# A change to a kernel

A Trainium2 kernel in Tile. Each change is traced through the code before it is run; then its result is given, and at the end why.

## The inputs

From the reference program:

~~~python
D_MODEL = 2048
BATCH = 1
SEQ = 512
DEPTH = 1
DEC_BATCH = 8
DEC_SEQ = 4
PAST_LEN = 2048
PAGE_SIZE = 128
N_META = 16
WINDOW = 128
BLOCK = 128
A_HEADS = 16
A_KV_HEADS = 4
A_GROUP = A_HEADS // A_KV_HEADS
A_HEAD_DIM = 64
A_ROT_DIM = A_HEAD_DIM // 4
A_ROPE_THETA = 500000.0
A_WIDTH = A_HEADS * A_HEAD_DIM
A_KV_WIDTH = A_KV_HEADS * A_HEAD_DIM
R_HEADS = 8
R_KEY_DIM = 128
R_VAL_DIM = 256
R_QK_WIDTH = R_HEADS * R_KEY_DIM
R_V_WIDTH = R_HEADS * R_VAL_DIM
R_ROPE_THETA = 10000.0
R_CHUNK = 128
EPS = 1e-6
GN_EPS = 1e-5
NEG_INF = -1e30
SPLITS = (A_WIDTH, A_KV_WIDTH, A_KV_WIDTH, A_WIDTH, R_QK_WIDTH, R_QK_WIDTH, R_V_WIDTH, R_V_WIDTH, D_MODEL, D_MODEL)
SPLIT_POINTS = tuple(int(s) for s in np.cumsum(SPLITS)[:-1])
IN_WIDTH = sum(SPLITS)
kernel_name = "hybrid_swa_sink_retention_meta_step"
_first_inputs = setup_inputs
_narrow_inputs = setup_inputs
~~~

The reference program's inputs, by name, type and shape:

~~~text
x_prompt: float32 [1, 512, 2048]
x_sample: float32 [8, 4, 2048]
cache_win_k: float32 [1, 8, 128, 4, 64]
cache_win_v: float32 [1, 8, 128, 4, 64]
state_ret: float32 [1, 8, 8, 128, 256]
meta_tokens: float32 [16, 2048]
norm_gain: float32 [1, 2048]
w_in: float32 [1, 2048, 12800]
q_norm_gain: float32 [1, 64]
k_norm_gain: float32 [1, 64]
attn_sinks: float32 [1, 16]
ret_gn_gain: float32 [1, 2048]
ret_gn_bias: float32 [1, 2048]
w_branch_attn: float32 [1, 1024, 2048]
w_branch_ret: float32 [1, 2048, 2048]
w_out: float32 [1, 2048, 2048]
~~~

## The kernel

This version passes the check below. Parts that the changes do not touch are left out, as marked.

~~~python
from contextlib import ExitStack
import numpy as np
import concourse.bass as bass
import concourse.tile as tile
from concourse import mybir
from concourse._compat import with_exitstack
F32 = mybir.dt.float32
F32R = mybir.dt.float32r
AF = mybir.ActivationFunctionType
ALU = mybir.AluOpType
AX = mybir.AxisListType
P = 128
D = 2048
NK = 16
SEQ = 512
NS = 32
NM = 16
TF = 560
TC = 544
NEG = -1e30
RH = 8
LG = np.log(1.0 - np.exp(np.linspace(np.log(1.0 / 32), np.log(1.0 / 512), RH))).astype(np.float32)
C_QA, C_KA, C_VA, C_ZA = 0, 1024, 1280, 1536
C_QR, C_KR, C_VR, C_ZR, C_GA, C_GR = 2560, 3584, 4608, 6656, 8704, 10752
def rope_angles(pos, rot, theta):
    half = rot // 2
    arg = np.float32(-np.log(theta) * 2.0) * np.arange(half, dtype=np.float32) / np.float32(rot)
    inv = np.exp(arg.astype(np.float64))
    ang = pos.astype(np.float32)[:, None] * inv.astype(np.float32)[None, :]
    a = ang.astype(np.float64)
    return np.cos(a).astype(np.float32), np.sin(a).astype(np.float32)
def shape_tables():
# ... lines 33 to 35 left out
    pos = np.concatenate([16 + np.arange(SEQ), 2048 + np.tile(np.arange(4), 8), np.arange(NM)])
# ... lines 37 to 77 left out
        for t1 in range(4):
# ... lines 79 to 90 left out
TABLES = shape_tables()
@with_exitstack
def hybrid_step(ctx: ExitStack, tc: tile.TileContext, A, O):
    nc = tc.nc
    NSLOT = 50
    NLATE = 27
    NRAW = 6
    NSPL = 6
    W_AHEAD = 3
    NACT = 4
    LAG = 2
    D2, D3, D4, DQ = 2, 4, 3, 5
    ctx.enter_context(tc.manual_schedule())
    const = ctx.enter_context(tc.tile_pool(name="const", bufs=1))
    slotp = ctx.enter_context(tc.tile_pool(name="slotp", bufs=NSLOT))
    spl = ctx.enter_context(tc.tile_pool(name="spl", bufs=NSPL))
    k4 = ctx.enter_context(tc.tile_pool(name="k4", bufs=NRAW))
    sm = ctx.enter_context(tc.tile_pool(name="sm", bufs=3))
    dram = ctx.enter_context(tc.tile_pool(name="dram", bufs=1, space=bass.MemoryType.DRAM))
    st_setup, st_att, st_ret = ExitStack(), ExitStack(), ExitStack()
    pmain = ctx.enter_context(tc.tile_pool(name="pmain", bufs=2, space=bass.MemoryType.PSUM))
    psetup = st_setup.enter_context(tc.tile_pool(name="psetup", bufs=4, space=bass.MemoryType.PSUM))
    att = st_att.enter_context(tc.tile_pool(name="att", bufs=1))
    pools = {}
    def slot(dt=F32, name="slot"):
        return slotp.tile([P, TF], dt, tag="slot", name=name)
    def t4(dt=F32, name="t4"):
        return k4.tile([P, 1024], dt, tag="k4", name=name)
    def psb(name="psb"):
        return pools["side"].tile([P, 512], F32, tag="ps", name=name)
    def psmain(name="pm"):
        return pmain.tile([P, 2, 512], F32, tag="pm", name=name)
    def cst(shape, name, src=None, dt=F32):
        t = const.tile(shape, dt, name=name)
        if src is not None:
            nc.sync.dma_start(t, src)
        return t
    def tr(out, in_, n=P):
        nc.tensor.transpose(out, in_, ident[:n, :n])
    def split(hi, lo, src, eng=nc.vector):
        nc.scalar.activation(out=hi, in_=src, func=AF.Copy)
        eng.tensor_tensor(out=lo, in0=src, in1=hi.bitcast(F32), op=ALU.subtract)
    def r3(ap, n):
        return ap.rearrange("p (a n) -> p a n", n=n)
    a_scr = dram.tile([8, P, TC], F32, name="a_scr")
    m_scr = dram.tile([NK, P, TC], F32, name="m_scr")
    g_scr = dram.tile([NK, P, TC], F32, name="g_scr")
    r_scr = dram.tile([NK, P, TC], F32, name="r_scr")
    s_scr = dram.tile([NK, P, TC], F32, name="s_scr")
# ... lines 140 to 144 left out
    xp = A["x_prompt"][0].rearrange("(i p) d -> i p d", p=P)
    def load_x(i, cs=range(4)):
        for c in cs:
            t = slot(name="xin")
            nc.sync.dma_start(t[:, :512], xp[i][:, c * 512:c * 512 + 512])
            xparts[i].append(t[:, :512])
    ident = const.tile([P, P], F32, name="ident")
    gains_r = const.tile([48, P], F32, name="gains_r")
    def load_ext():
        xparts[4] = []
        for c in range(2):
            t = t4(name="xext")
            cs = slice(c * 1024, c * 1024 + 1024)
            nc.sync.dma_start(t[0:NS], A["x_sample"].rearrange("b t d -> (b t) d")[:, cs])
            nc.sync.dma_start(t[NS:48], A["meta_tokens"][:, cs])
            xparts[4] += [t[:48, :512], t[:48, 512:1024]]
    def rsqrt(out, in_, scale, eps, n):
        p = in_.shape[0]
        nc.vector.tensor_scalar(out=out, in0=in_, scalar1=scale, scalar2=eps, op0=ALU.mult, op1=ALU.add)
        nc.gpsimd.tensor_tensor(out=out, in0=out, in1=nhalf[:p, :n], op=ALU.pow)
    gains = cst([P, 48], "gains")
    xrs = cst([P, 5], "xrs")
    def sq(i, c):
        n = P if i < 4 else 48
        junk = att.tile([P, 512], F32, name="xjunk", bufs=2)
        x = xparts[i][c]
        if c % 2 == 0:
            nc.scalar.activation(out=junk[:n, :512], in_=x, func=AF.Square, accum_out=ss[:n, i, c:c + 1])
        else:
            nc.vector.scalar_tensor_tensor(out=junk[:n, :512], in0=x, scalar=1.0, in1=x, op0=ALU.mult,
                                           op1=ALU.mult, accum_out=ss[:n, i, c:c + 1])
    def norm(i):
        n = P if i < 4 else 48
        r = xrs[:, i:i + 1]
        nc.vector.tensor_reduce(out=r, in_=ss[:, i], axis=AX.X, op=ALU.add)
        rsqrt(r, r, 1.0 / D, 1e-6, 1)
        for c in range(4):
            x = xparts[i][c]
            if c == 3:
                nc.scalar.activation(out=x, in_=x, func=AF.Copy, scale=r[:n])
            else:
                nc.vector.tensor_scalar(out=x, in0=x, scalar1=r[:n], scalar2=None, op0=ALU.mult)
    XH, XL = [], []
    def make_x(k, half):
# ... lines 189 to 191 left out
        px = psetup.tile([P, 512], F32, tag="px", name="px")
        c0, c1 = (0, 256) if half == 0 else (256, TF)
# ... lines 194 to 202 left out
    def start(j0, j1):
        load_x(0)
        nc.sync.dma_start(ident, A["c_ident"])
        for i, nm in enumerate(("norm_gain", "ret_gn_gain", "ret_gn_bias")):
            nc.sync.dma_start(gains_r[16 * i:16 * i + 16], A[nm].rearrange("o (k p) -> (o k) p", p=P))
        load_x(1)
        run_load(j0, 0)
        run_load(j0, 1)
        run_load(j1, 0)
        load_x(2)
        load_ext()
        load_x(3)
        run_load(j1, 1)
        for t, src in late_loads:
            nc.sync.dma_start(t, src)
        pg = psetup.tile([P, 512], F32, tag="px", name="pg")
        tr(pg[:, :48], gains_r, 48)
        nc.vector.tensor_copy(gains, pg[:, :48])
        for i in range(2):
            for c in range(4):
                sq(i, c)
            norm(i)
        for j in (j0, j1):
            j.cuts = ((0, 256), (256, TF))
        for k in range(3):
            make_x(k, 0)
        run_split(j0, 0)
        plan = {2: "20 21", 4: "22 23", 6: "n2", 9: "40 41", 10: "42 43", 11: "n4", 14: "30 31", 15: "32 33"}
        for k in range(NK):
            if k + 3 < NK:
                make_x(k + 3, 0)
            if k >= LAG:
                run_mm(j0, k - LAG, (0,))
            for o in plan.get(k, "").split():
                if o[0] == "n":
                    norm(int(o[1]))
                else:
                    sq(int(o[0]), int(o[1]))
            if k in (1, 5, 8):
                run_split(j0, {1: 1, 5: 2, 8: 3}[k])
            if k in (11, 13):
                run_split(j1, {11: 0, 13: 1}[k])
        norm(3)
        for k in range(NK - LAG, NK):
            run_mm(j0, k, (0,))
        for k in range(3):
            make_x(k, 1)
        j1.ahead = 8
        for k in range(j1.ahead):
            run_mm(j1, k, (0,))
        for k in range(NK):
            run_mm(j0, k, (1,))
            if k + 3 < NK:
                make_x(k + 3, 1)
            if k in (8, 13):
                run_split(j1, {8: 2, 13: 3}[k])
        st_setup.close()
        pools["side"] = ctx.enter_context(tc.tile_pool(name="pside", bufs=4, space=bass.MemoryType.PSUM))
        j0.evac(None)
    late_loads = []
    def lcst(shape, name, src, pool=const):
        t = pool.tile(shape, F32, name=name)
        late_loads.append((t, src))
        return t
# ... lines 267 to 269 left out
    qkg = att.tile([P, 2, 1, 64], F32, name="qkg")
# ... lines 271 to 273 left out
    sinkr = att.tile([P, 1], F32, name="sinkr")
    sel = lcst([16, P], "sel", A["c_sel"], pool=att)
    sinkc = lcst([16, 1], "sinkc", A["attn_sinks"].rearrange("o h -> h o"), pool=att)
    class Job:
        def __init__(self, w, c0, nk, rhs, n, evac, pre=None, need=None, kdone=None):
            self.w, self.c0, self.nk, self.rhs, self.n, self.evac = w, c0, nk, rhs, n, evac
            self.pre, self.need, self.kdone, self.cuts, self.ahead = pre, need, kdone, None, 0
            self.ps, self.raw = None, None
            self.nsteps = nk // 4
    class Pair:
        STEPS = ((1, 0, True), (6, 1, True), (5, 2, True), (7, 1, False), (2, 0, False), (4, 1, False), (3, 2, False))
        nsteps = 7
        count = [0]
        def __init__(self, w, c0, nk, rhs, n, evac, pre=None, need=None, func=AF.Copy):
            self.w, self.c0, self.nk, self.rhs, self.n, self.evac = w, c0, nk, rhs, n, evac
            self.pre, self.need, self.func = pre, need, func
            self.raw, self.wsp = {}, {}
            self.y, self.got = None, 0
    pair_banks = []
    borrowed = [3]
    def pair_load(job, q):
        f, k = ((0, 0), (1, 0), (1, 1), (0, 1))[q]
        kh = job.nk // 2
        t = t4(name="wraw")
        wv = job.w[k * kh * P:(k + 1) * kh * P, job.c0 + f * P:job.c0 + f * P + P].rearrange("(k p) c -> p k c", p=P)
        nc.sync.dma_start(r3(t[:, :kh * P], P), wv)
        job.raw[q] = t[:, :kh * P]
        job.got += 1
    def wsum(out, a, b):
        nc.vector.tensor_tensor(out=out, in0=a, in1=b, op=ALU.add)
    def pair_sum(job, s):
        n = job.nk // 2 * P
        r = job.raw
        if s == 0:
            r["x"] = t4(name="wsum")[:, :n]
            wsum(r["x"], r[0], r[1])
        elif s == 1:
            wsum(r[0], r["x"], r[2])
        elif s == 2:
            wsum(r[1], r[1], r[2])
        elif s == 3:
            wsum(r[0], r[0], r[3])
    def pair_split(job, s):
        n = job.nk // 2 * P
        r = job.raw
        if s == 0:
            pair_sum(job, 0)
        src = r[0] if s < 2 else r.pop({2: 1, 3: "x", 4: 3, 5: 2, 6: 0}[s])
        hi, lo = (spl.tile([P, 1024], F32R, tag="spl", name="wspl")[:, :n] for _ in range(2))
        split(hi, lo, src)
        job.wsp[s] = r3(hi, P), r3(lo, P)
        pair_sum(job, s + 1)
    def pair_step(job, s):
        if s == 0:
            if not pair_banks:
                pair_banks.extend(psb(f"pp{i}") for i in range(4))
            c = 3 * Pair.count[0]
            Pair.count[0] += 1
            job.ps = [pair_banks[(c + i) % 4][:, :job.n] for i in range(3)]
            job.y = job.pre()
        n = job.n
        form, bank, fresh = Pair.STEPS[s]
        wh, wl = job.wsp.pop(s)
        kh = job.nk // 2
        seq = [(wh, k, q) for k in range(kh) for q in range(2)] + [(wl, k, 0) for k in range(kh)]
        for i, (w, k, q) in enumerate(seq):
            nc.tensor.matmul(job.ps[bank], w[:, k], job.rhs(form, k)[q], start=fresh and i == 0,
                             stop=i == len(seq) - 1, skip_group_check=True)
            if i % 6 == 5:
                clock[0] += 1
                side_step()
        a, b, d = job.ps
        (y0a, y0b), (y1a, y1b) = ((y[:, :n], y[:, n:2 * n]) for y in job.y)
        if s == 0:
            nc.scalar.activation(out=y1a, in_=a, func=AF.Copy)
        elif s == 1:
            nc.vector.tensor_tensor(out=y0b, in0=b, in1=y1a, op=ALU.add)
        elif s == 3:
            nc.vector.tensor_tensor(out=y1b, in0=b, in1=y1a, op=ALU.add)
            nc.vector.scalar_tensor_tensor(out=y1b, in0=d, scalar=-1.0, in1=y1b, op0=ALU.mult, op1=ALU.subtract)
        elif s == 4:
            nc.scalar.activation(out=y0a, in_=a, func=job.func)
        elif s == 5:
            nc.vector.scalar_tensor_tensor(out=y1a, in0=b, scalar=-1.0, in1=y1a, op0=ALU.mult, op1=ALU.subtract)
        elif s == 6:
            nc.vector.tensor_tensor(out=y0b, in0=d, in1=y0b, op=ALU.add)
        job.evac(s)
    def run_load(job, hf):
        if isinstance(job, Pair):
            return pair_load(job, hf)
        if hf == 0:
            job.raw, job.wsp = job.raw or {}, {}
        raw = t4(name="wraw")
        nk, n = (2, 512) if job in outs else (8, P)
        wv = job.w[hf * nk * P:(hf + 1) * nk * P, job.c0:job.c0 + n].rearrange("(k p) c -> p k c", p=P)
        nc.sync.dma_start(r3(raw, n), wv)
        job.raw[hf] = raw
    def run_split(job, s, eng=nc.vector):
        if isinstance(job, Pair):
            return pair_split(job, s)
        if s == 0 and job.pre:
            job.pre()
        if job in outs:
            src = r3(job.raw[s // 2], 512)[:, s % 2]
            if s % 2:
                hi, lo = (late(F32R, "wspl")[:, :512] for _ in range(2))
            else:
                wt = spl.tile([P, 2, 512], F32R, tag="spl", name="wspl")
                hi, lo = wt[:, 0], wt[:, 1]
        else:
            src = r3(job.raw[s // 2], P)[:, 4 * (s % 2):4 * (s % 2) + 4]
            wt = spl.tile([P, 2, 4, P], F32R, tag="spl", name="wspl")
            hi, lo = wt[:, 0], wt[:, 1]
        split(hi, lo, src, eng)
        job.wsp[s] = hi, lo
        if s % 2 == 1 and job not in outs:
            job.raw.pop(s // 2)
    def run_mm(job, k, hs=(0, 1)):
        if k == 0 and not job.ps:
            job.ps = psmain("pproj")
        ps = job.ps
        cuts = job.cuts or ((0, job.n), (job.n, 2 * job.n))
        wh, wl = (w[:, k % 4] for w in job.wsp[k // 4])
        xh, xl = job.rhs(k)
        st, en = k == 0, k == job.nk - 1
        for w, x, a, e in ((wh, xh, st, False), (wh, xl, False, False), (wl, xh, False, en)):
            for h in hs:
                c0, c1 = cuts[h]
                nc.tensor.matmul(ps[:, h, :c1 - c0], w, x[:, c0:c1], start=a, stop=e)
    outs = []
    waiting, active = [], []
    clock = [0]
    def side_add(gen, delay=2):
        waiting.append([gen, clock[0] + delay])
    def side_step(nact=NACT, force=False):
        while waiting and len(active) < nact:
            active.append(waiting.pop(0))
        best = None
        for e in list(active):
            if e[1] <= clock[0] or force:
                if best is None or e[1] < best[1]:
                    best = e
                if not force:
                    break
        if best is None:
            return bool(active)
        try:
            d = next(best[0])
            best[1] = clock[0] + (d or 2)
        except StopIteration:
            active.remove(best)
        return True
    def side_drain(cond=lambda: False):
        while not cond() and (active or waiting):
            side_step(force=True)
    def run_jobs(jobs):
        steps = [(j, s) for j in jobs + outs for s in range(j.nsteps)]
        loads = [(j, h) for j in jobs + outs for h in range(4 if isinstance(j, Pair) else j.nsteps // 2)]
        start(jobs[0], jobs[1])
        loaded, done_ = 4, 8
        def held(job, s):
            return 2 if isinstance(job, Pair) else (s + 1) % 2 if job in outs else 1
        def lacking(job, s):
            return isinstance(job, Pair) and job.got < (3 if s < 2 else 4)
        def load_more():
            nonlocal loaded
            while loaded < len(loads):
                job = loads[loaded][0]
                live = sum(len(j.raw) for j in seen if j.raw)
                if isinstance(job, Pair) or job in outs:
                    spare = any(isinstance(j, Pair) and j.raw and not j.begun for j in seen + [job])
                    if live + spare >= NRAW - borrowed[0]:
                        return
                elif live >= 3:
                    return
                if job not in seen:
                    job.begun = False
                    job.raw = {}
                    seen.append(job)
                run_load(*loads[loaded])
                loaded += 1
        seen = [jobs[0], jobs[1]]
        for i, (j, s) in enumerate(steps):
            if i < 4:
                continue
            while done_ <= min(i + W_AHEAD, len(steps) - 1):
# ... lines 460 to 467 left out
                run_split(*steps[done_])
                steps[done_][0].begun = True
                done_ += 1
                load_more()
            seen[:] = [q for q in seen if q.raw or not getattr(q, "begun", True)]
            if isinstance(j, Pair):
                if s == 0 and j.need:
                    side_drain(j.need)
                pair_step(j, s)
                continue
            if j in outs:
                out_step(j, s)
                continue
            if s == 0 and j.need:
                side_drain(j.need)
            for k in range(4 * s, 4 * s + 4):
                run_mm(j, k, (1,) if k < j.ahead else (0, 1))
                if j.kdone:
                    j.kdone(k)
                if k == j.nk - 1:
                    j.evac(r3ps(j))
# ... lines 489 to 492 left out
    def r3ps(job):
        return job.ps[:, :, :job.n]
    def xr(k):
        return XH[k], XL[k]
    def evac_copy(ps, dst, n):
        nc.scalar.activation(out=r3(dst[:, :2 * n], n), in_=ps, func=AF.Copy)
    KH, KL = [None] * 4, [None] * 4
    done = {}
    rt = {}
    kxT = att.tile([P, 2, 48], F32, name="kxT")
    V4 = att.tile([P, 1024], F32, name="v4a")
    V4v = r3(V4, 256)
    vx = att.tile([48, 256], F32, name="vx")
    vz = att.tile([P, 4, 2, 64], F32, name="vz")
    nc.gpsimd.memset(vz, 0.0)
    vms = att.tile([P, 4, P], F32R, name="vms")
    qz = att.tile([P, 1024], F32, name="qz")
    qzv = qz.rearrange("p (b g c) -> p b g c", b=8, g=4)
    nc.gpsimd.memset(qz, 0.0)
    szs = att.tile([P, 8, 32], F32, name="szs")
    def to_tokens(raw, next_):
        kt = att.tile([P, 5, P], F32, tag="kt", name="kt", bufs=2)
        pa, pb = psb("pta"), psb("ptb")
        for i in range(4):
            tr(pa[:, i * P:i * P + P], raw[:, i * P:i * P + P])
        w = next_
        tr(pb[:w, :P], raw[:, SEQ:SEQ + w])
        nc.gpsimd.memset(kt[:, 4], 1.0)
        nc.scalar.activation(out=kt[:, 0:4], in_=r3(pa, P), func=AF.Copy)
        nc.vector.tensor_copy(kt[:w, 4], pb[:w, :P])
        return kt
    def norm_rope(kt, which):
        kv = kt.rearrange("p a (h d) -> p (a h) d", d=64)
        k4d = kt.rearrange("p a (h d) -> p a h d", d=64)
        sq = att.tile([P, 10, 64], F32, tag="sq", name="sq", bufs=1)
        nc.scalar.activation(out=sq, in_=kv, func=AF.Square)
        rs = sm.tile([P, 10, 1], F32, name="rs")
# ... lines 530 to 535 left out
        t1 = att.tile([P, 5, 2, 16], F32, name="rt1")
        t2 = att.tile([P, 5, 2, 16], F32, name="rt2")
# ... lines 538 to 543 left out
    def k_side(n, raw):
# ... lines 545 to 557 left out
        for j in range(2):
            kh, kl = (att.tile([P, TF], F32R, tag="kk", name=q, bufs=8) for q in ("kh", "kl"))
# ... lines 560 to 570 left out
        for b in range(8):
            nc.sync.dma_start(O["win_k_sample"][0, b, 124:128, 2 * n:2 * n + 2, :],
                         kt[4 * b:4 * b + 4, 4].rearrange("p (h d) -> p h d", d=64))
    def v_side(n, raw):
        pa, pb = psb("pva"), psb("pvb")
        for i in range(4):
# ... lines 577 to 579 left out
        cs = slice(n * P, n * P + P)
# ... lines 581 to 594 left out
    def pair_side(i, raw, get_sz):
# ... lines 596 to 604 left out
        Q = []
# ... lines 606 to 619 left out
        for blk in range(4):
            side_add(block_side(i, blk, Q, st, get_sz))
    def block_side(i, blk, Q, st, get_sz):
        g = i // 2
        nkeys = 272 if blk else 144
        c0 = 144 * (blk - 1) if blk else 0
# ... lines 626 to 629 left out
        mx = sm.tile([P, 2], F32, name="mx")
        sums = sm.tile([P, 2], F32, name="sums")
# ... lines 632 to 640 left out
        nmx = sm.tile([P, 2], F32, name="nmx")
        es = sm.tile([P, 2], F32, name="es")
# ... lines 643 to 654 left out
        pc = sm.tile([P, 4, 2, NM], F32, tag="s512", name="pc", bufs=9)
# ... lines 656 to 662 left out
        PT = slot(name="PT")
# ... lines 664 to 672 left out
        for src, rh in ((V4v[:, max(blk - 1, 0), gs], 0), (V4v[:, blk, gs], P)):
# ... lines 674 to 682 left out
        ms = st["ms"][:, blk * P:blk * P + P]
# ... lines 684 to 690 left out
        nc.tensor.matmul(po, vms[:, g], st["ms"][:, :512], start=False, stop=True, skip_group_check=True)
# ... lines 692 to 696 left out
    def sample_load(b2):
        t, m = att.tile([P, 1024], F32, name="kvc", bufs=2), slot(name="smk")
        tv = t.rearrange("p (s b d) -> p s b d", s=2, b=2)
        for q, nm in enumerate(("k", "v")):
            nc.sync.dma_start(tv[:, q], A["cache_win_" + nm][0, 2 * b2:2 * b2 + 2].rearrange("b p h d -> p b (h d)"))
        mv = r3(m[:, :352], 176)
        nc.sync.dma_start(mv, A["c_smask"][2 * b2:2 * b2 + 2].rearrange("b p n -> p b n"))
        return tv[:, 0], tv[:, 1], mv
    smp = []
    def sample_work(bb, st):
        for b in range(bb, 8, 2):
# ... lines 708 to 720 left out
            mx = sm.tile([P, 1], F32, name="smx")
            sums = sm.tile([P, 1], F32, name="ssum")
            nmx = sm.tile([P, 1], F32, name="snmx")
            es = sm.tile([P, 1], F32, name="ses")
# ... lines 725 to 737 left out
            PT = slot(name="sPT")
# ... lines 739 to 752 left out
    def sample_side():
# ... lines 754 to 773 left out
        oas = att.tile([P, 8, 8, 4], F32, tag="oas", name="oas", bufs=1)
# ... lines 775 to 790 left out
        pools["ret"] = st_ret.enter_context(tc.tile_pool(name="ret", bufs=1))
        for i in range(2):
            rt["qp", i] = pools["ret"].tile([P, 4, 32], F32, name=f"qpad{i}")
            rt["qd", i] = pools["ret"].tile([P, 2, 4, 32], F32, name=f"qpd{i}")
            nc.gpsimd.memset(rt["qp", i], 0.0)
            nc.gpsimd.memset(rt["qd", i], 0.0)
        for i in range(3):
            rt["rep", i] = pools["ret"].tile([P, P], F32, name=f"rep{i}")
            nc.gpsimd.memset(rt["rep", i], 0.0)
        done["ret"] = True
    def copy_windows():
        for nm in ("k", "v"):
            nc.sync.dma_start(O[f"win_{nm}_sample"][0, :, 0:124], A[f"cache_win_{nm}"][0, :, 4:128])
    w_in = A["w_in"][0]
    def job_raw(c0, n, after):
        def ev(ps):
            t = slot(name="raw")
            if job.cuts:
                for h, (a, b) in enumerate(job.cuts):
                    nc.scalar.activation(out=t[:, a:b], in_=job.ps[:, h, :b - a], func=AF.Copy)
            else:
                evac_copy(ps, t, n)
            side_add(after(t), 3)
        job = Job(w_in, c0, NK, xr, n, ev)
        return job
    szt = {}
    def job_act(c0, func, store):
        def ev(ps):
            t = slot(name="sz")
            nc.scalar.activation(out=r3(t[:, :TC], 272), in_=ps, func=func)
            store(t)
        return Job(w_in, c0, NK, xr, 272, ev)
    jobs = []
# ... lines 824 to 827 left out
    def mark(fn):
        jobs[-1].evac = (lambda e: (lambda ps: (e(ps), fn())))(jobs[-1].evac)
# ... lines 830 to 835 left out
    def load_rope():
        rt["c"], rt["s"] = slot(name="rcos"), slot(name="rsin")
        nc.sync.dma_start(rt["c"][:, :TF], A["c_rcos"])
        nc.sync.dma_start(rt["s"][:, :TF], A["c_rsin"])
    mark(load_rope)
    def job_rope(c0, n, store):
        def ev(ps):
            o, t = slot(name="rot"), slot(name="rtmp")
            c, s = r3(rt["c"][:, :2 * n], n), r3(rt["s"][:, :2 * n], n)
            ov, tv = r3(o[:, :2 * n], n), r3(t[:, :2 * n], n)
            nc.vector.tensor_tensor(out=ov, in0=ps, in1=c, op=ALU.mult)
            nc.vector.tensor_tensor(out=tv[0:64], in0=ps[64:128], in1=s[64:128], op=ALU.mult)
            nc.vector.tensor_tensor(out=tv[64:128], in0=ps[0:64], in1=s[0:64], op=ALU.mult)
            nc.gpsimd.tensor_tensor(out=o[:, :2 * n], in0=o[:, :2 * n], in1=t[:, :2 * n], op=ALU.add)
            store(o)
        return Job(w_in, c0, NK, xr, n, ev)
    def ret_side(h, R):
# ... lines 853 to 857 left out
        def r512(dt=F32, name="r512"):
            return rp_.tile([P, P], dt, tag="r512", name=name, bufs=7)
        def r1k(dt=F32, name="r1k"):
            return rp_.tile([P, 256], dt, tag="r1k", name=name, bufs=15)
        def r2k(dt=F32, name="r2k"):
            return rp_.tile([P, 512], dt, tag="r2k", name=name, bufs=7)
# ... lines 864 to 874 left out
        for t, src in zip(reps, (kT, R["v"][0], R["v"][1])):
# ... lines 876 to 915 left out
        kwm = rp_.tile([P, 1024], F32R, name="kwm")
# ... lines 917 to 919 left out
        Vh, Vl = t4(F32R, "rvh"), rp_.tile([P, 1024], F32R, name="rvl", bufs=1)
# ... lines 921 to 946 left out
        def split_state(c):
            Sh[c], Sl[c] = r1k(F32R, "Sh"), r1k(F32R, "Sl")
            split(Sh[c], Sl[c], S[c])
# ... lines 950 to 990 left out
        on = rp_.tile([P, 1024], F32, name="on")
        onv = r3(on, 256)
        ons = r1k(name="ons")
        def gnorm(srcs, dsts):
            k = len(srcs)
            st = sm.tile([P, 2, 6], F32, name="gst")
            mv = sm.tile([P, 2, 2], F32, name="gmv")
            rs = sm.tile([P, 2], F32, name="grs")
# ... lines 999 to 1032 left out
        if h == RH - 1:
            yield 1
            st_ret.close()
            pools["late"] = ctx.enter_context(tc.tile_pool(name="late", bufs=NLATE))
            done["late"] = True
            borrowed[0] = 0
    for h in range(RH):
        R = {"v": {}}
        jobs.append(job_rope(C_KR + h * P, 280, lambda t, R=R: R.__setitem__("k", t)))
        jobs.append(job_rope(C_QR + h * P, 272, lambda t, R=R: R.__setitem__("q", t)))
        for n in range(2):
            def ev(ps, R=R, n=n, h=h):
                t = slot(name="rvraw")
                evac_copy(ps, t, 280)
                R["v"][n] = t
                if n == 1:
                    side_add(ret_side(h, R))
            jobs.append(Job(w_in, C_VR + (2 * h + n) * P, NK, xr, 280, ev))
    RHI, RLO, AH, AL = [], [], [], []
    def late(dt=F32, name="late"):
        return pools["late"].tile([P, TC], dt, tag="late", name=name)
# ... lines 1054 to 1070 left out
    XF = []
    NPLAIN = 8
    free_late = [NLATE]
    def xtile(name):
        if free_late[0]:
            free_late[0] -= 1
            return late(F32R, name)
        return slot(F32R, name)
    def sum_forms(b11, b12, b21, b22, u, t):
        h = 272
        nc.vector.tensor_tensor(out=u[:, :h], in0=b11, in1=b12, op=ALU.subtract)
        nc.vector.scalar_tensor_tensor(out=u[:, h:TC], in0=u[:, :h], scalar=-1.0, in1=b22, op0=ALU.mult,
                                       op1=ALU.subtract)
        nc.vector.tensor_tensor(out=t[:, :h], in0=b22, in1=b12, op=ALU.subtract)
        nc.vector.scalar_tensor_tensor(out=t[:, h:TC], in0=u[:, h:TC], scalar=-1.0, in1=b21, op0=ALU.mult,
                                       op1=ALU.subtract)
# ... lines 1087 to 1110 left out
    def flush():
        while pending:
            pending.pop(0)()
    def gate_pair(c0, func, scr, n, gate=None):
        t = {}
        def pre():
            t["y"] = [slot(name="gy") for _ in range(2)]
            return t["y"]
        def store(i):
            y = t["y"][i][:, :TC]
            if gate:
                nc.vector.tensor_tensor(out=y, in0=y, in1=t["r"][i][:, :TC], op=ALU.mult)
            nc.sync.dma_start(scr[n + i], y)
        def last():
            y = t["y"][0][:, 272:TC]
            nc.scalar.activation(out=y, in_=y, func=func)
            store(0)
        def steps(s):
            if s == 0:
                flush()
            if s == 2 and gate:
                t["r"] = [slot(name="rv") for _ in range(2)]
                for i in range(2):
                    nc.sync.dma_start(t["r"][i][:, :TC], scr[n + i])
            if s == 6:
                y = t["y"][1][:, :TC]
                nc.scalar.activation(out=y, in_=y, func=func)
                store(1)
                if job is gates[-1]:
                    last()
                else:
                    pending.append(last)
            if s == 0 and job is gates[-1]:
                side_add(load_split(a_scr, 8, AH, AL, lambda: True, late))
        job = Pair(w_in, c0 + n * P, NK, lambda p, k: XF[k][p], 272, steps, pre=pre,
                   need=lambda: len(XF) == 8, func=func)
        return job
    def gate_store(n):
        def f(t):
            r = slot(name="rv")
            nc.sync.dma_start(r[:, :TC], r_scr[n])
            nc.vector.tensor_tensor(out=t[:, :TC], in0=t[:, :TC], in1=r[:, :TC], op=ALU.mult)
            nc.sync.dma_start(r_scr[n], t[:, :TC])
        return f
# ... lines 1155 to 1163 left out
    def ftile(dt, name):
        if free_slots[0]:
            free_slots[0] -= 1
            return slot(dt, name)
        return late(dt, name)
    RF = []
    def load_forms(scr, nkh, forms):
        h = 272
        borrowed[0] = 2
        for k in range(nkh):
            t1, t2 = slot(name="ld"), slot(name="ld")
            nc.sync.dma_start(t1[:, :TC], scr[k])
            nc.sync.dma_start(t2[:, :TC], scr[k + nkh])
            yield 3
            u, t = t4(name="fu"), t4(name="ft")
            sum_forms(t1[:, :h], t1[:, h:TC], t2[:, :h], t2[:, h:TC], u, t)
            yield 3
            f = {}
            one = ftile(F32R, "f1")
            split(one[:, :h], one[:, h:TC], t1[:, :h])
            f[1] = one[:, :h], one[:, h:TC]
            for src, (p, q) in ((t2, (2, 3)), (u, (5, 6)), (t, (7, 4))):
                hi, lo = ftile(F32R, "fh"), ftile(F32R, "fl")
                split(hi[:, :TC], lo[:, :TC], src[:, :TC])
                f[p] = hi[:, :h], lo[:, :h]
                f[q] = hi[:, h:TC], lo[:, h:TC]
                yield 3
            forms.append(f)
        borrowed[0] = 0
    def job_ya(n):
        t = {}
        def pre():
            t[0] = slot(name="sga")
            nc.sync.dma_start(t[0][:, :TC], s_scr[n])
        def ev(ps):
            tv = r3(t[0][:, :TC], 272)
            nc.vector.tensor_tensor(out=tv, in0=ps, in1=tv, op=ALU.mult)
            nc.sync.dma_start(m_scr[n], t[0][:, :TC])
        return Job(A["w_branch_attn"][0], n * P, 8, lambda k: (AH[k], AL[k]), 272, ev, pre=pre,
                   need=lambda: len(AH) == 8)
    for n in range(NK):
        jobs.append(job_ya(n))
        if n == 0:
            mark(lambda: side_add(load_forms(r_scr, 8, RF)))
    M32 = {}
    MH, ML, MS = [], [], []
    def mtile(name):
        return slot(F32R, name)
    def split_m(k):
        h, l = mtile("mh"), mtile("ml")
        split(h[:, :512], l[:, :512], M32[k][:, :512])
        if not MS:
            MS.append(slot(name="ms"))
        nc.gpsimd.tensor_copy(MS[0][:, 32 * k:32 * k + 32], M32[k][:, 512:TC])
        MH.append(h)
        ML.append(l)
    def job_yr(q):
        t = {}
        end = q == NK // 2 - 1
        def pre():
            t["y"] = [late(name="y") for _ in range(2)]
            return t["y"]
        def fetch():
            t["s"], t["m"] = [slot(name="sgl") for _ in range(2)], [late(name="m1l") for _ in range(2)]
            for i in range(2):
                nc.sync.dma_start(t["s"][i][:, :TC], g_scr[2 * q + i])
                nc.sync.dma_start(t["m"][i][:, :TC], m_scr[2 * q + i])
        def finish(i):
            y, m = t["y"][i][:, :TC], t["m"][i][:, :TC]
            nc.vector.tensor_tensor(out=y, in0=y, in1=t["s"][i][:, :TC], op=ALU.mult)
            nc.vector.tensor_tensor(out=m, in0=m, in1=y, op=ALU.add)
            if q in AWAY:
                nc.sync.dma_start(m_scr[2 * q + i], m)
            else:
                M32[2 * q + i] = t["m"][i]
        def steps(s):
            if q and s in (1, 3):
                rest[q - 1](s // 2)
            if s == 2:
                fetch()
            if not end:
                return
            if s == 3:
                for k in (2 * p + i for p in AWAY for i in range(2)):
                    M32[k] = slot(name="m1l")
                    nc.sync.dma_start(M32[k][:, :TC], m_scr[k])
            for k in {3: range(2), 4: range(2, 5), 5: range(5, 8), 6: range(8, 14)}.get(s, ()):
                split_m(k)
            if s == 6:
                finish(0)
                finish(1)
                split_m(14)
                split_m(15)
        rest.append(finish)
        return Pair(A["w_branch_ret"][0], 2 * q * P, NK, lambda p, k: RF[k][p], 272, steps, pre=pre,
                    need=lambda: len(RF) == 8)
    AWAY = (4, 5)
    rest = []
    for q in range(NK // 2):
        jobs.append(job_yr(q))
    banks = []
    xsm = A["x_sample"].rearrange("b t d -> (b t) d")
    ysm = O["y_sample"].rearrange("b t d -> (b t) d")
    def out_mm(j, blk, k):
        wh, wl = j.wsp[k]
        h, l = (m[k][:, blk * P:blk * P + P] for m in (MH, ML))
        for i, (x, w) in enumerate(((h, wh), (h, wl), (l, wh))):
            nc.tensor.matmul(j.banks[blk], x, w, start=k == 0 and i == 0, stop=k == NK - 1 and i == 2)
    def out_sample(j, k0):
        for g in range(4):
            k = k0 + g
            nc.tensor.matmul(j.banks[4][32 * g:32 * g + 32], MS[0][:, 32 * k:32 * k + 32],
                             r3(j.raw[k // 2], 512)[:, k % 2], start=k0 == 0, stop=k0 == NK - 4, skip_group_check=True)
            if g % 2:
                j.raw.pop(k // 2)
    def out_load(j):
        cs = slice(j.c0, j.c0 + 512)
        for blk in range(4):
            t = late(name="xres")
            nc.sync.dma_start(t[:, :512], A["x_prompt"][0, blk * P:blk * P + P, cs])
            j.x.append(t[:, :512])
        t = late(name="xs")
        nc.sync.dma_start(t[:NS, :512], xsm[:, cs])
        j.x.append(t[:NS, :512])
    def out_evac(j, blk):
        cs = slice(j.c0, j.c0 + 512)
        o, x = j.banks[blk], j.x[blk]
        if blk < 4:
            n = 2 if j is outs[-1] and blk == 3 else 1
            for i in range(n):
                c = slice(i * 512 // n, (i + 1) * 512 // n)
                nc.vector.tensor_tensor(out=x[:, c], in0=o[:, c], in1=x[:, c], op=ALU.add)
                nc.sync.dma_start(O["y_prompt"][0, blk * P:blk * P + P, cs][:, c], x[:, c])
        else:
            for i in range(4):
                nc.vector.tensor_tensor(out=x, in0=o[32 * i:32 * i + 32], in1=x, op=ALU.add)
            nc.sync.dma_start(ysm[:, cs], x)
    def out_step(j, s):
        if not banks:
            side_drain()
            banks.extend(psb(f"pout{i}") for i in range(4))
            for i in range(2):
                t = psmain(name=f"pout{4 + i}")
                banks.extend(t[:, q] for q in range(2))
        if s == 0:
            j.x, j.banks = [], [banks[i] for i in ((0, 1, 2, 3, 4), (6, 7, 0, 1, 5), (2, 3, 6, 7, 4),
                                                   (0, 1, 2, 3, 5))[outs.index(j)]]
        if s == 6:
            out_load(j)
        last = j is outs[-1]
        if not last or s < NK - 4:
            for blk in range(4):
                out_mm(j, blk, s)
        if s % 4 == 3:
            out_sample(j, s - 3)
        if s == NK - 1:
            for blk in (4, 0, 1, 2, 3) if last else range(5):
                if last and blk < 4:
                    for k in range(NK - 4, NK):
                        out_mm(j, blk, k)
                out_evac(j, blk)
    for c in range(4):
        j = Job(A["w_out"][0], c * 512, NK, None, 0, None)
        j.nsteps = NK
        outs.append(j)
    run_jobs(jobs)
    side_drain()
_INS = ["x_prompt", "x_sample", "cache_win_k", "cache_win_v", "state_ret", "meta_tokens", "norm_gain", "w_in",
        "q_norm_gain", "k_norm_gain", "attn_sinks", "ret_gn_gain", "ret_gn_bias", "w_branch_attn",
        "w_branch_ret", "w_out"]
_OUTS = [("y_prompt", (1, 512, 2048)), ("y_sample", (8, 4, 2048)), ("win_k_prompt", (1, 1, 128, 4, 64)),
         ("win_v_prompt", (1, 1, 128, 4, 64)), ("ret_prompt", (1, 1, 8, 128, 256)),
         ("win_k_sample", (1, 8, 128, 4, 64)), ("win_v_sample", (1, 8, 128, 4, 64)),
         ("ret_sample", (1, 8, 8, 128, 256))]
def kernel(**inputs):
# ... lines 1339 to 1341 left out
    arrays, ins, outs = {}, {}, {}
# ... lines 1343 to 1345 left out
    for name, a in arrays.items():
        ins[name] = nc.dram_tensor(name, a.shape, mybir.dt.from_np(a.dtype), kind="ExternalInput").ap()
    for name, shape in _OUTS:
        outs[name] = nc.dram_tensor("o_" + name, shape, F32, kind="ExternalOutput").ap()
# ... lines 1350 to 1354 left out
~~~

## The check

Each version is built for the chip and then run in the instruction-level simulator with its race detector on. The run must end, and the outputs must be finite and agree with the reference within bounds. A version can fail by a data race, a semaphore race, a deadlock, NaN or inf, wrong values, a read of memory that it has not written, or a refusal by the build. The simulator fills memory that was never written with NaN and refuses most reads of bytes that still belong to an earlier tile. Tile gives a tile its slot at its first write; tiles of one tag take their slots in the order in which the code first writes them, while other ready work may be reordered; a deadlock over slots is found when the kernel is built. The race detector takes semaphore waits and drains, with what follows from them, as order. Queue order serves between TensorE's matmuls and transposes, except in the row-tile case below; on another engine it does not order a compute instruction's write after an earlier compute instruction's read, whatever the distance. It also counts as data races, when nothing orders them, two engines on one PSUM bank and 32-partition quadrant, reads included; two matmuls from different row tiles of one tiling mode into one bank and quadrant; and two Pool instructions in which different Q7 cores both read or both write the same 16 partitions, the cores being counted from each operand's start partition. A wait on an engine's compute instruction covers its earlier compute instructions. Most reads of SBUF or PSUM bytes last written under another tensor's name are refused, padding included.

## Change 1, to the kernel above

~~~diff
--- before.py
+++ after.py
@@ -278,12 +278,13 @@
         def __init__(self, w, c0, nk, rhs, n, evac, pre=None, need=None, kdone=None):
             self.w, self.c0, self.nk, self.rhs, self.n, self.evac = w, c0, nk, rhs, n, evac
             self.pre, self.need, self.kdone, self.cuts, self.ahead = pre, need, kdone, None, 0
+            self.banked, self.tile = False, None
             self.ps, self.raw = None, None
             self.nsteps = nk // 4
     class Pair:
         STEPS = ((1, 0, True), (6, 1, True), (5, 2, True), (7, 1, False), (2, 0, False), (4, 1, False), (3, 2, False))
         nsteps = 7
-        count = [0]
+        bank = 0
         def __init__(self, w, c0, nk, rhs, n, evac, pre=None, need=None, func=AF.Copy):
             self.w, self.c0, self.nk, self.rhs, self.n, self.evac = w, c0, nk, rhs, n, evac
             self.pre, self.need, self.func = pre, need, func
@@ -327,8 +328,8 @@
         if s == 0:
             if not pair_banks:
                 pair_banks.extend(psb(f"pp{i}") for i in range(4))
-            c = 3 * Pair.count[0]
-            Pair.count[0] += 1
+            c = Pair.bank
+            Pair.bank += 3
             job.ps = [pair_banks[(c + i) % 4][:, :job.n] for i in range(3)]
             job.y = job.pre()
         n = job.n
@@ -364,33 +365,29 @@
         if hf == 0:
             job.raw, job.wsp = job.raw or {}, {}
         raw = t4(name="wraw")
-        nk, n = (2, 512) if job in outs else (8, P)
-        wv = job.w[hf * nk * P:(hf + 1) * nk * P, job.c0:job.c0 + n].rearrange("(k p) c -> p k c", p=P)
-        nc.sync.dma_start(r3(raw, n), wv)
+        wv = job.w[hf * 8 * P:(hf + 1) * 8 * P, job.c0:job.c0 + P].rearrange("(k p) c -> p k c", p=P)
+        nc.sync.dma_start(r3(raw, P), wv)
         job.raw[hf] = raw
     def run_split(job, s, eng=nc.vector):
         if isinstance(job, Pair):
             return pair_split(job, s)
         if s == 0 and job.pre:
             job.pre()
-        if job in outs:
-            src = r3(job.raw[s // 2], 512)[:, s % 2]
-            if s % 2:
-                hi, lo = (late(F32R, "wspl")[:, :512] for _ in range(2))
-            else:
-                wt = spl.tile([P, 2, 512], F32R, tag="spl", name="wspl")
-                hi, lo = wt[:, 0], wt[:, 1]
-        else:
-            src = r3(job.raw[s // 2], P)[:, 4 * (s % 2):4 * (s % 2) + 4]
-            wt = spl.tile([P, 2, 4, P], F32R, tag="spl", name="wspl")
-            hi, lo = wt[:, 0], wt[:, 1]
+        src = r3(job.raw[s // 2], P)[:, 4 * (s % 2):4 * (s % 2) + 4]
+        wt = spl.tile([P, 2, 4, P], F32R, tag="spl", name="wspl")
+        hi, lo = wt[:, 0], wt[:, 1]
         split(hi, lo, src, eng)
         job.wsp[s] = hi, lo
-        if s % 2 == 1 and job not in outs:
+        if s % 2 == 1:
             job.raw.pop(s // 2)
     def run_mm(job, k, hs=(0, 1)):
         if k == 0 and not job.ps:
-            job.ps = psmain("pproj")
+            if job.banked:
+                job.ps = [pair_banks[(Pair.bank + h) % 4] for h in range(2)]
+                Pair.bank += 2
+            else:
+                t = job.tile = psmain("pproj")
+                job.ps = [t[:, h] for h in range(2)]
         ps = job.ps
         cuts = job.cuts or ((0, job.n), (job.n, 2 * job.n))
         wh, wl = (w[:, k % 4] for w in job.wsp[k // 4])
@@ -399,8 +396,7 @@
         for w, x, a, e in ((wh, xh, st, False), (wh, xl, False, False), (wl, xh, False, en)):
             for h in hs:
                 c0, c1 = cuts[h]
-                nc.tensor.matmul(ps[:, h, :c1 - c0], w, x[:, c0:c1], start=a, stop=e)
-    outs = []
+                nc.tensor.matmul(ps[h][:, :c1 - c0], w, x[:, c0:c1], start=a, stop=e)
     waiting, active = [], []
     clock = [0]
     def side_add(gen, delay=2):
@@ -427,12 +423,12 @@
         while not cond() and (active or waiting):
             side_step(force=True)
     def run_jobs(jobs):
-        steps = [(j, s) for j in jobs + outs for s in range(j.nsteps)]
-        loads = [(j, h) for j in jobs + outs for h in range(4 if isinstance(j, Pair) else j.nsteps // 2)]
+        steps = [(j, s) for j in jobs for s in range(j.nsteps)]
+        loads = [(j, h) for j in jobs for h in range(4 if isinstance(j, Pair) else j.nsteps // 2)]
         start(jobs[0], jobs[1])
         loaded, done_ = 4, 8
         def held(job, s):
-            return 2 if isinstance(job, Pair) else (s + 1) % 2 if job in outs else 1
+            return 2 if isinstance(job, Pair) else 1
         def lacking(job, s):
             return isinstance(job, Pair) and job.got < (3 if s < 2 else 4)
         def load_more():
@@ -440,7 +436,7 @@
             while loaded < len(loads):
                 job = loads[loaded][0]
                 live = sum(len(j.raw) for j in seen if j.raw)
-                if isinstance(job, Pair) or job in outs:
+                if isinstance(job, Pair):
                     spare = any(isinstance(j, Pair) and j.raw and not j.begun for j in seen + [job])
                     if live + spare >= NRAW - borrowed[0]:
                         return
@@ -475,9 +471,6 @@
                     side_drain(j.need)
                 pair_step(j, s)
                 continue
-            if j in outs:
-                out_step(j, s)
-                continue
             if s == 0 and j.need:
                 side_drain(j.need)
             for k in range(4 * s, 4 * s + 4):
@@ -485,13 +478,11 @@
                 if j.kdone:
                     j.kdone(k)
                 if k == j.nk - 1:
-                    j.evac(r3ps(j))
+                    j.evac(j.ps if j.banked else j.tile[:, :, :j.n])
                 clock[0] += 1
                 side_step()
                 if k % 2:
                     side_step()
-    def r3ps(job):
-        return job.ps[:, :, :job.n]
     def xr(k):
         return XH[k], XL[k]
     def evac_copy(ps, dst, n):
@@ -807,7 +798,7 @@
             t = slot(name="raw")
             if job.cuts:
                 for h, (a, b) in enumerate(job.cuts):
-                    nc.scalar.activation(out=t[:, a:b], in_=job.ps[:, h, :b - a], func=AF.Copy)
+                    nc.scalar.activation(out=t[:, a:b], in_=job.ps[h][:, :b - a], func=AF.Copy)
             else:
                 evac_copy(ps, t, n)
             side_add(after(t), 3)
@@ -1206,15 +1197,12 @@
         if n == 0:
             mark(lambda: side_add(load_forms(r_scr, 8, RF)))
     M32 = {}
-    MH, ML, MS = [], [], []
+    MH, ML = [], []
     def mtile(name):
         return slot(F32R, name)
     def split_m(k):
         h, l = mtile("mh"), mtile("ml")
-        split(h[:, :512], l[:, :512], M32[k][:, :512])
-        if not MS:
-            MS.append(slot(name="ms"))
-        nc.gpsimd.tensor_copy(MS[0][:, 32 * k:32 * k + 32], M32[k][:, 512:TC])
+        split(h[:, :TC], l[:, :TC], M32[k][:, :TC])
         MH.append(h)
         ML.append(l)
     def job_yr(q):
@@ -1261,71 +1249,96 @@
     rest = []
     for q in range(NK // 2):
         jobs.append(job_yr(q))
-    banks = []
+    OF = []
+    NPO = 4
+    free_out = [20]
     xsm = A["x_sample"].rearrange("b t d -> (b t) d")
     ysm = O["y_sample"].rearrange("b t d -> (b t) d")
-    def out_mm(j, blk, k):
-        wh, wl = j.wsp[k]
-        h, l = (m[k][:, blk * P:blk * P + P] for m in (MH, ML))
-        for i, (x, w) in enumerate(((h, wh), (h, wl), (l, wh))):
-            nc.tensor.matmul(j.banks[blk], x, w, start=k == 0 and i == 0, stop=k == NK - 1 and i == 2)
-    def out_sample(j, k0):
-        for g in range(4):
-            k = k0 + g
-            nc.tensor.matmul(j.banks[4][32 * g:32 * g + 32], MS[0][:, 32 * k:32 * k + 32],
-                             r3(j.raw[k // 2], 512)[:, k % 2], start=k0 == 0, stop=k0 == NK - 4, skip_group_check=True)
-            if g % 2:
-                j.raw.pop(k // 2)
-    def out_load(j):
-        cs = slice(j.c0, j.c0 + 512)
-        for blk in range(4):
-            t = late(name="xres")
-            nc.sync.dma_start(t[:, :512], A["x_prompt"][0, blk * P:blk * P + P, cs])
-            j.x.append(t[:, :512])
-        t = late(name="xs")
-        nc.sync.dma_start(t[:NS, :512], xsm[:, cs])
-        j.x.append(t[:NS, :512])
-    def out_evac(j, blk):
-        cs = slice(j.c0, j.c0 + 512)
-        o, x = j.banks[blk], j.x[blk]
-        if blk < 4:
-            n = 2 if j is outs[-1] and blk == 3 else 1
-            for i in range(n):
-                c = slice(i * 512 // n, (i + 1) * 512 // n)
-                nc.vector.tensor_tensor(out=x[:, c], in0=o[:, c], in1=x[:, c], op=ALU.add)
-                nc.sync.dma_start(O["y_prompt"][0, blk * P:blk * P + P, cs][:, c], x[:, c])
-        else:
-            for i in range(4):
-                nc.vector.tensor_tensor(out=x, in0=o[32 * i:32 * i + 32], in1=x, op=ALU.add)
-            nc.sync.dma_start(ysm[:, cs], x)
-    def out_step(j, s):
-        if not banks:
-            side_drain()
-            banks.extend(psb(f"pout{i}") for i in range(4))
-            for i in range(2):
-                t = psmain(name=f"pout{4 + i}")
-                banks.extend(t[:, q] for q in range(2))
-        if s == 0:
-            j.x, j.banks = [], [banks[i] for i in ((0, 1, 2, 3, 4), (6, 7, 0, 1, 5), (2, 3, 6, 7, 4),
-                                                   (0, 1, 2, 3, 5))[outs.index(j)]]
+    def otile(name):
+        if free_out[0]:
+            free_out[0] -= 1
+            return late(F32R, name)
+        return slot(F32R, name)
+    def out_forms():
+        h = 272
+        borrowed[0] = 2
+        while len(MH) < NK:
+            yield 1
+        for k in range(8):
+            u, t = t4(name="ou"), t4(name="ot")
+            t1, t2 = M32[k], M32[k + 8]
+            sum_forms(t1[:, :h], t1[:, h:TC], t2[:, :h], t2[:, h:TC], u, t)
+            yield 2
+            f = {1: (MH[k][:, :h], ML[k][:, :h])}
+            for p, c in ((2, 0), (3, h)):
+                f[p] = MH[k + 8][:, c:c + h], ML[k + 8][:, c:c + h]
+            for src, (p, q) in ((u, (5, 6)), (t, (7, 4))):
+                hi, lo = otile("ofh"), otile("ofl")
+                split(hi[:, :TC], lo[:, :TC], src[:, :TC])
+                f[p] = hi[:, :h], lo[:, :h]
+                f[q] = hi[:, h:TC], lo[:, h:TC]
+                yield 2
+            OF.append(f)
+        borrowed[0] = 0
+    def out_load(n):
+        cs = slice(n * P, n * P + 256)
+        x = [slot(name="xres") for _ in range(2)]
+        for i in range(2):
+            nc.sync.dma_start(r3(x[i][:, :512], 256),
+                              A["x_prompt"][0, 256 * i:256 * i + 256, cs].rearrange("(b p) c -> p b c", p=P))
+        xs = late(name="xs")
+        nc.sync.dma_start(xs[:NS, :256], xsm[:, cs])
+        return x + [xs]
+    def out_side(n, y, x):
+        cs = slice(n * P, n * P + 256)
+        pt, ps = psmain("pout"), psmain("pouts")
+        for i in range(2):
+            for b in range(2):
+                for j in range(2):
+                    c = 256 * b + P * j
+                    tr(pt[:, i, c:c + P], y[j][:, 256 * i + P * b:256 * i + P * b + P])
+            nc.vector.tensor_tensor(out=x[i][:, :512], in0=pt[:, i], in1=x[i][:, :512], op=ALU.add)
+            nc.sync.dma_start(O["y_prompt"][0, 256 * i:256 * i + 256, cs].rearrange("(b p) c -> p b c", p=P),
+                              r3(x[i][:, :512], 256))
+            yield 2
+        for j in range(2):
+            tr(ps[:NS, 0, P * j:P * j + P], y[j][:, SEQ:TC])
+        nc.vector.tensor_tensor(out=x[2][:NS, :256], in0=ps[:NS, 0, :256], in1=x[2][:NS, :256], op=ALU.add)
+        nc.sync.dma_start(ysm[:, cs], x[2][:NS, :256])
+    oy, ox = {}, {}
+    def job_out(n):
+        def ev(ps):
+            y = oy[n] = late(name="oy")
+            for h in range(2):
+                nc.scalar.activation(out=y[:, 272 * h:272 * h + 272], in_=ps[h][:, :272], func=AF.Copy)
+            if n % 2:
+                side_add(out_side(n - 1, [oy.pop(n - 1), oy.pop(n)], ox.pop(n - 1)))
+            else:
+                ox[n] = out_load(n)
+        job = Job(A["w_out"][0], n * P, NK, lambda k: (MH[k], ML[k]), 272, ev, need=lambda: len(MH) == NK)
+        job.banked = True
+        return job
+    def out_pair(n):
+        t = {}
+        def pre():
+            t["y"] = [late(name="oy") for _ in range(2)]
+            return t["y"]
+        def steps(s):
+            if s == 2:
+                t["x"] = out_load(n)
+            if s == 6:
+                side_add(out_side(n, t["y"], t["x"]), 1)
+        return Pair(A["w_out"][0], n * P, NK, lambda p, k: OF[k][p], 272, steps, pre=pre, need=lambda: len(OF) == 8)
+    mark_last = jobs[-1].evac
+    def with_forms(s):
+        mark_last(s)
         if s == 6:
-            out_load(j)
-        last = j is outs[-1]
-        if not last or s < NK - 4:
-            for blk in range(4):
-                out_mm(j, blk, s)
-        if s % 4 == 3:
-            out_sample(j, s - 3)
-        if s == NK - 1:
-            for blk in (4, 0, 1, 2, 3) if last else range(5):
-                if last and blk < 4:
-                    for k in range(NK - 4, NK):
-                        out_mm(j, blk, k)
-                out_evac(j, blk)
-    for c in range(4):
-        j = Job(A["w_out"][0], c * 512, NK, None, 0, None)
-        j.nsteps = NK
-        outs.append(j)
+            side_add(out_forms())
+    jobs[-1].evac = with_forms
+    for n in range(NPO):
+        jobs.append(job_out(n))
+    for n in range(NPO, NK, 2):
+        jobs.append(out_pair(n))
     run_jobs(jobs)
     side_drain()
 _INS = ["x_prompt", "x_sample", "cache_win_k", "cache_win_v", "state_ret", "meta_tokens", "norm_gain", "w_in",
~~~

### Trace

1. The diff, in order.
 - `Job` gains `banked`, `tile`; `Pair.count` becomes `Pair.bank`, a cursor over the four `pair_banks`.
 - `run_load` and `run_split` lose the `outs` shape: every plain job loads [128, 8, 128] into tag k4 and splits into tag spl.
 - `run_mm` holds `job.ps` as a list of two banks, from `pair_banks` or from a pmain tile.
 - `run_jobs` drops `outs`; evacuation receives `j.ps` or `j.tile[:, :, :j.n]`.
 - `split_m` splits all 544 columns; `MS` goes.
 - The `w_out` product becomes four banked Jobs (`NPO = 4`), then six Pairs, with forms made in `out_forms` (tags late, slot, k4), transposes in pmain, and `oy`/`xs` in tag late.

2. Does the bank cursor keep the old rotation? Before, `c = 3 * Pair.count[0]`; now `Pair.bank` grows by 3 per Pair and by 2 per banked Job. A Job takes banks (c, c+1) mod 4, a Pair (c..c+2) mod 4. The banks inside one job are distinct, and `start` falls on each bank's first matmul of the job. A banked Job's matmuls cover `[:, :272]`, and `ps[h][:, :272]` reads just those. `pair_banks` is filled by the gate Pairs, before any banked job. This closes.

3. Does any caller still index `job.ps` as a 3-D tile? `job_raw` was changed to `job.ps[h][:, :b - a]`; `start` calls `j0.evac(None)` with cuts set, so that branch is taken. Other plain jobs receive `j.tile[:, :, :j.n]`, the shape `r3ps` gave. `job_out.ev` gets the list. This closes.

4. Does `split_m` read unwritten bytes? `M32[k][:, :TC]` is written in full by the DMA of `m_scr` and the addition in `finish`, or by the reload for `AWAY`. MH and ML are written over `:TC`. `f[1]` uses columns 0:272, `f[2]` and `f[3]` use both halves of row k+8. All are written before the reads.

5. Is the slot tag (50) large enough? MH and ML hold 32 to the end. `AWAY` rows 8..11 hold 4 until forms 0..3 are summed. The forms past the first 20 take 12. `xres` takes 2 per column pair. With forms complete: 32 + 12 + 2 + 2 = 48, and 50 with a further pair. It fits.

6. Is tag late (27) large enough while `out_forms` runs? Holdings when `out_forms` starts: `t["m"]` is late for every q outside `AWAY = (4, 5)`, so M32 rows 0..7 and 12..15 are 12 late tiles. Each lives until `sum_forms(M32[k], M32[k + 8])`. RF, AH and XF have had their last reads issued, and the last `y` tiles end in `finish`.

7. The timing of the generator by hand, with T the clock at the last yr Pair's `s == 6`. `side_add` makes it due at T+2; MH already has 16 entries, so it does not yield at `yield 1`. Each k takes three yields of 2: sum 0 at T+2, its splits at T+4 and T+6, sum 1 at T+8, sum 2 at T+14, sum 3 at T+20, sum 4 at T+26 with splits at T+28 and T+30, sum 5 at T+32. `job_out(0)` runs k = 0..15, so its `ev` falls at T+15; `job_out(1)`'s at T+31.

8. Tag late, counted at these points. At T+15: rows left 12 − 3 = 9, form tiles 8, then `oy[0]` and `xs` from `out_load(0)`: 19. After T+24: sums 0..3 are past, rows left 8, form tiles 16, plus 2: 26. Sum 4 frees rows 4 and 12: rows left 6 (5, 6, 7, 13, 14, 15). T+28 adds 2: 6 + 18 + 2 = 26. T+30 adds the 19th and 20th form tile: 6 + 20 + 2 = 28 against `NLATE = 27`. The first 20 `otile` calls all take late, since `free_out = [20]`.

9. Can `oy[0]` or `xs` be gone by then? Both are read only in `out_side(0, ...)`, added by `job_out(1)`'s `ev` at T+31, after T+30 in the code. That work also needs `oy[1]`, a late tile first written after the 20th form tile. Tiles of one tag are first written in code order, so `oy[1]` stands behind the blocked tile. `xs` waits for `ps` with both halves from `y[0]` and `y[1]`. Forms 0..4 are read only in `out_pair`, later still.

10. Can an M32 row be released out of turn? The blocked write is the `lo` subtraction of form (7, 4) at k = 4, reading `t`. The next release is rows 5 and 13, after sum 5, which the code puts behind that subtraction on VectorE. Suppose sum 5 is moved ahead: it needs fresh `u` and `t` from tag k4, `NRAW = 6`.

11. Tag k4 at T+30. Splits run `W_AHEAD = 3` steps ahead. At `job_out(1)` s = 2, `job_out(2)` s = 1 is split and its raw 0 popped; `load_more` then brings `job_out(3)` raw 1 (live 3). The next load is the first Pair's: 3 + 0 < 6 − 2, so it is issued, making live 4. So raw tiles hold 4: `job_out(2)` raw 1, `job_out(3)` raws 0 and 1, the Pair's raw 0. With `u` and `t` of k = 4 that is 6. New `u` can take old `u`'s slot after its split; new `t` needs old `t`, held by the blocked subtraction, or `job_out(2)` raw 1, whose last split (s = 3) is written at the next step. In code that split follows sum 5 at T+32. Moving it ahead as well would free a slot, so the ring is complete in code order, and opens only if several VectorE and ScalarE items overtake a blocked one. Lines 460 to 467 of `run_jobs`, left out, sit in the split loop; the loads counted here rest on the printed lines.

12. Does `manual_schedule` make overtaking likely? The kernel interleaves its side work by hand with a clock, and the VectorE instruction that needs the slot comes before those that release it. The Trainium skill's VectorE queue is strict FIFO, so at run time nothing passes it.

13. Remaining places. `out_side` transposes write `pt[:, i, c:c + P]` for b, j in {0, 1}: columns 0..511, all read afterwards. `ps[:NS, 0, :256]` is written by two transposes from 32 columns. `x` tiles are loaded before the additions, and each addition has one PSUM input. No operand there breaks a rule.

14. Weighing. Bank rotation, shapes, written bytes and slot tag close. Tag late is asked for 28 live tiles out of 27, with the next release standing behind the request in code and fed through a full k4. The forecast is a slot cycle found by the build; the doubt left is how far reordering can open it.

Verdict before the run: it deadlocks (chance of passing: 20 in 100).

### Result

The version deadlocked.

~~~text
DeadlockException: Deadlock detected!
Tile ofl_19604 (needed by I-19606, InstTensorTensor from kernel.py::132) is waiting for a slot of tag 'late' of pool 'late' (bufs=27); all of that tag's slots are held by m1l_17957, m1l_18186, m1l_18187, m1l_18880, m1l_19106, m1l_19107, ofh_19349, ofh_19368, ofh_19407, ofh_19423, ofh_19469, ofh_19490, ofh_19527, ofh_19543, ofh_19584, ofh_19603, ofl_19350, ofl_19369, ofl_19408, ofl_19424, ofl_19470, ofl_19491, ofl_19528, ofl_19544, ofl_19585, oy_19460, xs_19467.
If the tiles on a line above must be live at the same time, raise bufs= for their tag or give some of them another tag.
  line 1363, in kernel: with tile.TileContext(nc) as tc:
~~~

## Trying a fix

Step 8 found it: 28 tiles of tag late against `bufs=27`. The holders are its six `m1l` rows, 19 form tiles, `oy_19460` and `xs_19467`; the waiting `ofl_19604` is the 20th form tile. To also seat `oy[1]` before sum 5, two form tiles must leave the tag.

~~~diff
--- before.py
+++ after.py
@@ -1252,5 +1252,5 @@
     OF = []
     NPO = 4
-    free_out = [20]
+    free_out = [18]
     xsm = A["x_sample"].rearrange("b t d -> (b t) d")
     ysm = O["y_sample"].rearrange("b t d -> (b t) d")
~~~

At T+30 tag late holds 6 + 18 + 2 = 26, and `oy[1]` at T+31 makes 27; sum 5 then releases two rows. Tag slot takes 14 form tiles: 32 + 14 = 46, plus two or at most four `xres`, within 50. The AWAY rows are gone before the first form tile enters slot. The Pairs need 18 + 4 late tiles. The exact fit at T+31, the left-out split-loop lines and the unrun output Pairs remain as risks. Chance of passing: 80 in 100.

The patched version passed the check.

The run confirms that `free_out = [18]` cures the fault for the check; the patched version was not run on a chip. It adds no order and keeps the whole change, giving up two spare places of tag slot. "two form tiles must leave the tag" is too strong: `oy`, placed in `ev`, or `xs`, placed in `out_load`, are others that could. The peaks of 27 and 50 were not printed.

## Why change 1 failed

The case turns on the rule in the check's terms that tiles of one tag are first written in code order, and on the written order that `tc.manual_schedule()` keeps on VectorE, where sum 5 stands behind the blocked subtraction. A release that stands later in the code can therefore not meet a request beyond the tag's size if its work needs a tile of that tag first written after the blocked one, as `out_side` needs `oy[1]`. Another later release can meet it only if its work does not stand behind the blocked write in the written order kept on an engine; sum 5 does, on VectorE. Before the change, tag `late` held no output forms, and `split_m` had made its last read of every `M32` row before the output product began, so no row waited there for a later sum.

On a chip. The build stops while the instructions are being ordered, so no program exists and nothing reaches a chip.

The trace in hindsight. The forecast was right, by the right cause. Steps 8, 9 and 10 decided it, and they hold: the count, the two tiles that could not yet leave, and the subtraction that stops. Step 11's k4 account is not confirmed, since the message lists only `late` and the count touches `run_jobs`, of which lines are left out; the trace says so. The doubt left in step 14, that a reordering could open the ring, is settled by the message. The patched version passed with the split of form tiles between the two tags as its one difference.

To carry over. When a change moves several kinds of tile into one tag, count the live tiles at each trip of the interleaved generator, not only at its end: here the total peaks mid-way, while old rows are not yet summed and new form tiles have already been taken.
